# A change to a kernel

A Trainium2 kernel in raw Bass. Each change is traced through the code before it is run; then its result is given, and at the end why.

## The inputs

From the reference program:

~~~python
D_MODEL = 1024
BATCH = 1
SEQ = 1024
DEPTH = 1
CHUNK = 64
D_MIX = D_MODEL
W_GROUP = D_MIX // 4
GMLP_GROUPS = 4
GMLP_DG = W_GROUP // GMLP_GROUPS
GMLP_CHUNK = 128
DSA_HEADS = 4
DSA_HEAD_DIM = W_GROUP // DSA_HEADS
IDX_HEADS = 8
IDX_DIM = 32
DSA_TOPK = 256
DSA_QBLK = 128
POOL_GROUPS = 4
POOL_DG = W_GROUP // POOL_GROUPS
POOL_WINDOWS = (2, 4, 8, 16)
SWA_HEADS = 4
SWA_KV_HEADS = 2
SWA_HEAD_DIM = W_GROUP // SWA_HEADS
SWA_WINDOW = 128
REL_BUCKETS = 32
REL_MAX_DIST = 1024
D_FF = 2816
CONV_WIDTH = 3
EPS = 1e-6
NEG_INF = -1e30
IN_WIDTHS = (2 * W_GROUP,
             W_GROUP, W_GROUP, W_GROUP,
             IDX_HEADS * IDX_DIM, IDX_DIM, IDX_HEADS,
             W_GROUP,
             W_GROUP,
             SWA_KV_HEADS * SWA_HEAD_DIM,
             SWA_KV_HEADS * SWA_HEAD_DIM)
N_IN = (2 * W_GROUP + 3 * W_GROUP + IDX_HEADS * IDX_DIM + IDX_DIM + IDX_HEADS
        + W_GROUP + W_GROUP + 2 * SWA_KV_HEADS * SWA_HEAD_DIM)
def setup_inputs(seed: int = 0) -> dict:
    key = jax.random.key(seed)
    ks = jax.random.split(key, 20)
    def nrm(k, shape, s):
        return jax.random.normal(k, shape, jnp.float32) * s
    return {
        "x": nrm(ks[0], (BATCH, SEQ, D_MODEL), 1.0),
        "c": nrm(ks[1], (BATCH, D_MODEL), 1.0),
        "w_ada": nrm(ks[2], (DEPTH, D_MODEL, 6 * D_MODEL), 0.5 * D_MODEL ** -0.5),
        "b_ada": nrm(ks[3], (DEPTH, 6 * D_MODEL), 0.01),
        "norm1_g": 1.0 + nrm(ks[4], (DEPTH, D_MODEL), 0.02),
        "norm2_g": 1.0 + nrm(ks[5], (DEPTH, D_MODEL), 0.02),
        "w_in": nrm(ks[6], (DEPTH, D_MODEL, N_IN), D_MODEL ** -0.5),
        "gmlp_ws": nrm(ks[7], (DEPTH, GMLP_GROUPS, GMLP_CHUNK, GMLP_CHUNK), GMLP_CHUNK ** -0.5),
        "gmlp_bs": 1.0 + nrm(ks[8], (DEPTH, GMLP_GROUPS, GMLP_CHUNK), 0.02),
        "pool_w": nrm(ks[9], (DEPTH, POOL_GROUPS, POOL_DG, POOL_DG), POOL_DG ** -0.5),
        "pool_scale": 0.5 + nrm(ks[10], (DEPTH, W_GROUP), 0.1),
        "swa_sinks": nrm(ks[11], (DEPTH, SWA_HEADS), 0.5),
        "rel_bias": nrm(ks[12], (REL_BUCKETS, DSA_HEADS + SWA_HEADS), 0.5),
        "mix_out_g": 1.0 + nrm(ks[13], (DEPTH, D_MIX), 0.02),
        "w_out": nrm(ks[14], (DEPTH, D_MIX, D_MODEL), D_MIX ** -0.5),
        "ffn_w_up": nrm(ks[15], (DEPTH, D_MODEL, 2 * D_FF), D_MODEL ** -0.5),
        "ffn_conv_w": nrm(ks[16], (DEPTH, CONV_WIDTH, D_FF), CONV_WIDTH ** -0.5),
        "ffn_conv_b": nrm(ks[17], (DEPTH, D_FF), 0.01),
        "ffn_w_down": nrm(ks[18], (DEPTH, D_FF, D_MODEL), D_FF ** -0.5),
        "final_g": 1.0 + nrm(ks[19], (D_MODEL,), 0.02),
    }
def setup_inputs(seed=0):
    import zlib
    import numpy as np
    out = dict(_drawn_inputs(seed))
    spreads = {}
    factors = {'b_ada': 3.544,
     'norm1_g': 5.956,
     'norm2_g': 8.0,
     'gmlp_bs': 8.0,
     'swa_sinks': 8.0,
     'mix_out_g': 8.0,
     'ffn_conv_b': 8.0,
     'final_g': 2.83}
    for name, (base, spread) in spreads.items():
        noise = np.random.default_rng([zlib.crc32(name.encode()), seed]).standard_normal(out[name].shape)
        drawn = base * np.exp(spread * noise) if base else spread * noise
        out[name] = __import__('jax').numpy.asarray(drawn.astype(out[name].dtype))
    for name, factor in factors.items():
        out[name] = (out[name] * factor).astype(out[name].dtype)
    return out
~~~

## The kernel

This version passes the check below. Parts that the changes do not touch are left out, as marked.

~~~python
from contextlib import ExitStack
import numpy as np
import concourse.bass as bass
from concourse import mybir
F32 = mybir.dt.float32
F32R = mybir.dt.float32r
ALU = mybir.AluOpType
ACT = mybir.ActivationFunctionType
AX = mybir.AxisListType.X
P = 128
D = 1024
S = 1024
KD = D // P
NBLK = S // P
HALF = 512
HB = HALF // P
# ... lines 17 to 29 left out
U_QI, U_KIWI, U_Q, U_K, U_V, U_C, U_DQ, U_DK, U_DV, U_A = 0, 2, 3, 5, 7, 9, 11, 13, 14, 15
N_IN = 19
# ... lines 32 to 34 left out
N_UNITS = N_IN + N_HALF
WI_COL = 32
TOP_BLOCKS = range(2, NBLK)
LATE_BLOCKS = range(HB, NBLK)
# ... lines 39 to 48 left out
def build(nc, a, out):
    with ExitStack() as ctx:
# ... lines 51 to 54 left out
        RA, RB, RC, RD, RE, RG, RH = 0, 65536, 98304, 131072, 155648, 163840, 180736
# ... lines 56 to 93 left out
        cond = at("cond", [P, D], RB + 28672)
# ... lines 95 to 107 left out
        w_ada0 = at("w_ada0", [P, 2, 2, D], RD)
# ... lines 109 to 113 left out
        diag_y = at("diag_y", [P, 4, HB, P], RE)
# ... lines 115 to 130 left out
        ident = small("ident", [P, P])
# ... lines 132 to 143 left out
        ada = small("ada", [P, 48])
# ... lines 145 to 161 left out
        ps = ctx.enter_context(nc.psum_tensor("ps", [P, 8, 512], F32))
# ... lines 163 to 168 left out
        def backwards(ap):
            *dims, (step, n) = ap.ap
            return bass.AP(tensor=ap.tensor, offset=ap.offset + step * (n - 1), ap=[*dims, [-step, n]])
# ... lines 172 to 180 left out
        ada_summed = sem("ada_summed")
# ... lines 182 to 222 left out
        v_out = sem("v_out")
# ... lines 224 to 275 left out
        def link(eng, s, ins):
            chain[s.name] = chain.get(s.name, 0) + 1
            ins.then_inc(s, 1)
            eng.wait_ge(s, chain[s.name])
        def half_base(h):
            return N_IN + N_HALF * h
# ... lines 282 to 288 left out
        N_SEQ = N_IN + 2 * N_HALF
        N_FIRST = 4
        DOT_UNIT = 5
# ... lines 292 to 296 left out
        Y_BANKS = (0, 1, 6, 7)
        ADA_UNIT = 3
        EARLY = [b for b in TOP_BLOCKS if b not in LATE_BLOCKS]
        TOP_STEPS = N_IN - DOT_UNIT
        early_steps = {step: 2 if step < DOT_STEPS else 4 if step < DOT_STEPS + 2 else 3
                       for step in range(1, TOP_STEPS)}
        assert sum(early_steps.values()) == ROUNDS
        N1 = KD
        def w_of(n):
            at_ = {0: 0, 1: 1, N_FIRST: 2}.get(n)
# ... lines 307 to 309 left out
        def bank_of(n):
            return 2 * (n if n < N_FIRST else n % 2)
        def turned_through(I):
            return sum(-(-(J // HEADS + 1) // 4) for J in range(I + 1))
        def q_place(b):
            return 2 * (b // HB) + b % 2
# ... lines 316 to 325 left out
        def _(sp):
            sp.dma_start(cond[:], a["c"].partition_broadcast(P)).then_inc(c_loaded, 16)
# ... lines 328 to 330 left out
            for name, dst in (("b_ada", b_ada), ("norm_g", norm_g), ("ident", ident)):
                sp.dma_start(dst[:], a[name]).then_inc(first_params_loaded, 16)
            w = a["w"].rearrange("u p k c -> u p (k c)")
            def load(n):
                if n >= 2:
                    sp.wait_ge(w_lo_ready, n - 1)
                sp.dma_start(w_raw[:, n % 2], w[n]).then_inc(w_loaded[n % 2], 16)
            wa = a["w_ada"].rearrange("(c p) d -> p c d", p=P)
            def load_ada(i):
                if i >= 2:
                    sp.wait_ge(ada_summed, 2 * (i - 1))
                for j in range(2):
                    sp.dma_start(w_ada0[:, i % 2, j], wa[:, KD * j + i]).then_inc(ada_w_first[i], 16)
            load_ada(0)
            load_ada(1)
            load(0)
            load(1)
            sp.dma_start(rel[:], a["rel_bias"]).then_inc(rel_loaded, 16)
            sp.dma_start(onehot[:], a["onehot"]).then_inc(rel_loaded, 16)
            for name, dst in (("mix_g", mix_g), ("fin_g", fin_g), ("conv_w", conv_w), ("gm_b", gm_b),
                              ("ws_t", ws_t), ("pool_c", pool_c)):
                sp.dma_start(dst[:], a[name]).then_inc(params_loaded, 16)
            sp.dma_start(sinks[:], a["sinks"].partition_broadcast(P)).then_inc(params_loaded, 16)
            sp.dma_start(pool_s[:], a["pool_s"].partition_broadcast(P)).then_inc(params_loaded, 16)
            load_ada(2)
            load(2)
            load_ada(3)
            load(3)
            for i in range(4, KD):
                load_ada(i)
            load(4)
            load(5)
            sp.wait_ge(unit_done, 2)
            for n in range(ADA_UNIT, N_IN):
                if N_FIRST <= n < N_IN - 2:
                    load(n + 2)
                for c in (16 + 2 * (n - ADA_UNIT), 17 + 2 * (n - ADA_UNIT)):
                    if c >= 18:
                        sp.wait_ge(ada_rest_summed, c - 17)
                    sp.dma_start(w_ada1[:, c % 2], wa[:, c]).then_inc(ada_w_rest[c % 2], 16)
            load(N_IN)
            load(N_IN + 1)
            sp.wait_ge(ada_rest_summed, 32)
            sp.wait_ge(bias_row_stored, 16)
            sp.dma_start(swa_bias[:], bass.AP(tensor=f_dram, offset=HEADS * (S + P), ap=[[1, P], [S + P, HEADS], [1, 2 * P]])).then_inc(swa_table_loaded, 16)
            sp.dma_start(pool_w[:], a["pool_w"]).then_inc(pool_w_loaded, 16)
            sp.wait_ge(unit_done, N_IN)
            for b in range(2):
                load_queries(sp, b)
            for h in range(2):
                nb = half_base(h)
                with sp.Fori(1 - h, N_HALF // 2, 1) as i:
                    for j in range(2):
                        sp.wait_ge(w_lo_ready, nb + j - 1 + 2 * i)
                        sp.dma_start(w_raw[:, (nb + j) % 2], w[N_IN + j + 2 * i]
                                     ).then_inc(w_loaded[(nb + j) % 2], 16)
            for n in range(N_SEQ, N_SEQ + 2):
                sp.wait_ge(w_lo_ready, n - 1)
                sp.dma_start(w_raw[:, n % 2], w[0]).then_inc(w_loaded[n % 2], 16)
        @block.gpsimd
        def _(pool):
            def w_lo_unit(slot, ready, i=None):
                pool.wait_ge(w_hi_ready, ready)
                pool.tensor_tensor(r(w_lo[:, slot]), w_raw[:, slot], w_hi[:, slot],
                                   ALU.subtract).then_inc(w_lo_ready, 1)
            def lo(n):
                hi_t, lo_t = w_of(n)
# ... lines 398 to 401 left out
            def doubled(src, win, dst, row):
                plink(pool.tensor_tensor(dst[row:P, 2 * win - 1:], src[row:P, 2 * win - 1:],
                                         src[row:P, win - 1:16 + S - win], ALU.add))
            def pool_out(tile, row, sums, win):
                rows = slice(row, row + 64)
                plink(pool.tensor_tensor(sums[rows, 16:32], sums[rows, 16:32], pool_c[rows, tile], ALU.mult))
                plink(pool.tensor_scalar(sums[rows, 32:], sums[rows, 32:], 1.0 / win, None, ALU.mult))
# ... lines 409 to 412 left out
            for n in range(N_FIRST):
# ... lines 414 to 416 left out
            pool.wait_ge(w_lo_ready, N_FIRST)
            pool.memset(ws_t[64:128, :, 0:64], 0.0).then_inc(consts_set, 1)
            pool.wait_ge(consts_set, 4)
            lo(N_FIRST)
            def ada_products(n):
                for c in (16 + 2 * (n - ADA_UNIT), 17 + 2 * (n - ADA_UNIT)):
                    pool.wait_ge(ada_w_rest[c % 2], 16 * (n - ADA_UNIT + 1))
                    t = w_ada1[:, c % 2]
                    pool.tensor_tensor(t, t, cond[:], ALU.mult).then_inc(ada_weighted, 1)
# ... lines 426 to 430 left out
            ada_products(ADA_UNIT)
            query_key_lo(U_Q)
            for n in range(N_FIRST, N_IN):
# ... lines 434 to 464 left out
            pool.wait_ge(unit_done, N_IN)
            sink_column(0)
            sink_column(1)
            lo(N_IN + 1)
# ... lines 469 to 471 left out
            def masked_bias(I):
# ... lines 473 to 475 left out
                pool.tensor_tensor(bias_m[:, I % 2, 0:P * (b + 1)],
                                   backwards((bias_1 if b >= HB else bias_0)[:, hd, 0:P * (b + 1)]),
                                   score[:, SC[b]:SC[b] + P * (b + 1)], ALU.add).then_inc(bias_and_mask, 1)
            for b in range(NBLK):
# ... lines 480 to 485 left out
                pool.tensor_tensor(gm_sq[:, b % 2], vn[:, b], vn[:, b], ALU.mult).then_inc(ln_centred, 1)
# ... lines 487 to 489 left out
            for h in range(2):
# ... lines 491 to 497 left out
                for I in range(HEADS * max(2, HB * h) + 2 * h, HEADS * HB * (h + 1)):
                    masked_bias(I)
                pairs(nb, N_OUT // 2)
                for g, nf, nu, nd, f0 in group_bases(h):
# ... lines 502 to 509 left out
                    if h == 0 and g == 2:
                        tables_ready(1)
                        for I in range(HEADS * HB, HEADS * HB + 2):
# ... lines 513 to 515 left out
        def _(act):
            def split_hi(slot, ready_sem, ready, used):
# ... lines 518 to 520 left out
                act.activation(r(w_hi[:, slot]), w_raw[:, slot], ACT.Copy).then_inc(w_hi_ready, 1)
            def hi(n):
                rs, rv = raw_ready(n)
                act.wait_ge(rs, rv)
                if n > N_FIRST:
                    act.wait_ge(unit_done, n - 1)
                act.activation(r(w_of(n)[0]), w_raw[:, n % 2], ACT.Copy).then_inc(w_hi_ready, 1)
            def hi_in(n, i, step=2):
                rs, rv = raw_ready(n)
                split_hi(n % 2, rs, rv + 8 * step * i, n - 1 + step * i)
            act.wait_ge(c_loaded, 16)
            act.activation(cond[:], cond[:], ACT.Silu).then_inc(cond_ready, 1)
            for n in range(KD):
                act.wait_ge(x_loaded[n // 2], 16)
                if n >= 2:
                    act.wait_ge(squares_added, n - 1)
                act.activation(sq_x[:, n % 2], x_sb[:, n], ACT.Square, scale=D ** -0.5).then_inc(squares_ready, 1)
            def root(m, bank, blocks=HB):
                act.wait_ge(mean_square, m + 1)
                act.activation(root_s[:, 0:blocks], ps[:, bank, 0:blocks], ACT.Sqrt, bias=eps[:]).then_inc(root_ready, 1)
            root(0, 4, NBLK)
            hi(0)
# ... lines 543 to 554 stand in the diff
                    act.activation(r(hi_t(g)), tmp[:, g % 2], ACT.Identity, bias=bias(g)).then_inc(norm_hi, 1)
            def h_tile(g):
                act.wait_ge(norm_scaled, g + 1)
                act.activation(r(h_hi[:, g]), h_t[:, g % 2], ACT.Identity, bias=mod[:, g:g + 1]).then_inc(norm_hi, 1)
            h_tile(0)
            hi(3)
            for g in range(1, KD):
                h_tile(g)
            act.wait_ge(bias_row_stored, 16)
            hi(N_FIRST)
            def relus(quad):
                for i in range(4 * quad, 4 * quad + 4):
                    n = DOTS[i][2]
                    act.wait_ge(dots_done, i + 1)
                    act.activation(ps[:, 4 + i % 4, 0:n], ps[:, 4 + i % 4, 0:n], ACT.Relu,
                                   scale=IDX_DIM ** -0.5).then_inc(relu_ready, 1)
                b = DOTS[i][0]
                if b + 2 < NBLK and DOTS[i + 1][0] != b:
                    stack_queries(b + 2)
            def v_evac(g):
# ... lines 575 to 581 stand in the diff
                                  qi_dram.ap()[part].rearrange("h d s -> d h s")[:, :, P * b:P * b + P]
                                  ).then_inc(qi_loaded[b % 2], 16)
            def evac(n):
                act.wait_ge(unit_done, n + 1)
                src = ps[:, bank_of(n):bank_of(n) + 2].rearrange("p b c -> p (b c)")
                f = ACT.Copy
                if n == U_KIWI:
                    for j in range(2):
                        act.activation(r(ki_st[IDX_DIM * j:IDX_DIM * j + IDX_DIM]), src[0:IDX_DIM], ACT.Copy)
                    dst = kiwi[:]
                elif n < U_KIWI:
                    dst = r(qi_hi[:, n])
                elif n < U_V:
                    if n > U_Q:
                        act.wait_ge(qk_lo_ready, n - U_Q)
                    dst = qk_f[:]
                elif n < U_C:
                    dst = stage[n - U_V][:]
                elif n < U_DQ:
                    dst = zc[n - U_C][:, 16:]
                elif n < U_DK:
                    dst = dq[:, n - U_DQ]
                elif n == U_DK:
                    dst = dk[:]
                elif n == U_DV:
                    dst = stage[2][:]
                else:
                    dst, f = za_t[:, n - U_A], ACT.Gelu_apprx_tanh
                act.activation(dst, src, f).then_inc(unit_out, 1)
                if U_Q <= n < U_V:
                    act.wait_ge(unit_out, n + 1)
                    if n > U_Q:
                        act.wait_ge(qk_stored, 32 * (n - U_Q))
                    act.activation(r(qk_hi[:]), qk_f[:], ACT.Copy).then_inc(qk_hi_ready, 1)
            def ada_sums(n):
                for c in (16 + 2 * (n - ADA_UNIT), 17 + 2 * (n - ADA_UNIT)):
                    act.wait_ge(ada_weighted, c - 15)
                    t = w_ada1[:, c % 2]
                    act.activation(t, t, ACT.Copy, accum_out=ada[:, c:c + 1]).then_inc(ada_rest_summed, 1)
            def store_index_queries(n):
                act.wait_ge(unit_out, n + 1)
                act.wait_ge(qi_lo_ready, n + 1)
                for part, t in enumerate((qi_hi, qi_lo)):
                    act.dma_start(qi_dram.ap()[part, 4 * n:4 * n + 4].rearrange("h d s -> (h d) s"),
                                  t[:, n]).then_inc(qi_stored, 16)
            evac(0)
            evac(1)
            store_index_queries(0)
            evac(U_KIWI)
            store_index_queries(1)
            evac(U_Q)
            hi(N_FIRST + 1)
# ... lines 634 to 640 stand in the diff
                step = n - DOT_UNIT
                if 0 <= step < DOT_STEPS:
                    relus(2 * step)
                if U_Q < n <= U_V:
                    act.wait_ge(qk_lo_ready, n - U_Q)
                    for part, t in enumerate((qk_hi, qk_lo)):
                        act.dma_start(qk_dram.ap()[part, 2 * (n - 1 - U_Q):2 * (n - U_Q)].rearrange("h d s -> (h d) s"),
                                      t[:]).then_inc(qk_stored, 16)
                if n == U_V + 1:
                    act.wait_ge(qk_stored, 128)
# ... lines 651 to 666 stand in the diff
            hi(N_IN + 1)
            act.dma_start(bias_0[:], bias_rows).then_inc(table_loaded, 16)
            for b in range(NBLK):
                c0 = P if b == 0 else 0
                act.wait_ge(swa_max, b + 1)
                lg = logit[:, b % 2]
                for h in range(HEADS):
                    act.activation(lg[:, h, c0:], lg[:, h, c0:], ACT.Exp, bias=sm_neg[:, b % 3, h:h + 1],
                                   accum_out=sm_sum[:, b % 3, h:h + 1]).then_inc(swa_exp, 1)
                for j in range(2):
                    act.wait_ge(swa_turned, 2 * b + j + 1)
                    if b >= 2 and j == 0:
                        act.wait_ge(swa_product, b - 1)
                    src = ps[:, 6 if j == 0 else 1].rearrange("p (h c) -> p h c", h=4)
                    if c0:
                        act.activation(p_t[:, b % 2, 4 * j + 1:4 * j + 4:2], src[:, 1::2], ACT.Copy).then_inc(swa_probs, 1)
                    else:
                        act.activation(p_t[:, b % 2, 4 * j:4 * j + 4], src, ACT.Copy).then_inc(swa_probs, 1)
            act.wait_ge(ln_var_ready, NBLK)
            act.activation(st2[:, 0:32], st[:, 0:32], ACT.Sqrt, bias=eps[:], scale=1.0 / 64).then_inc(ln_root_ready, 1)
            n_pt = [0]
            for h in range(2):
                nb = half_base(h)
                def exps(i):
                    b = HB * h + i // 2
                    for e in range(2):
# ... lines 693 to 696 left out
                        act.activation(lg, lg, ACT.Exp, bias=sm_neg[:, b % 2, hd:hd + 1],
                                       accum_out=sm_sum[:, b % 2, hd:hd + 1]).then_inc(dsa_exp, 1)
                def probs_back(i):
                    b = HB * h + i // 2
                    for e in range(2):
                        I = HEADS * b + 2 * (i % 2) + e
                        for t in range(0, b + 1, 4):
# ... lines 704 to 707 left out
                            act.activation(p_t[:, I % 2, t:t + m],
                                           ps[:, 6 if n_pt[0] % 2 == 0 else 1].rearrange("p (h c) -> p h c", h=4)[:, 0:m],
                                           ACT.Copy).then_inc(dsa_probs, 1)
                            n_pt[0] += 1
                def y_squares(b):
# ... lines 713 to 719 left out
                    for m in range(4):
                        at_ = 4 * (b % HB) + m
                        act.activation(junk[:, m], y[:, b, W * m:W * m + W], ACT.Square,
                                       accum_out=st[:, at_:at_ + 1]).then_inc(y_squares_ready, 1)
# ... lines 724 to 731 left out
                for i in range(2 * HB):
                    probs_back(i)
                    if i in (0, 2):
                        b = HB * h + i // 2
# ... lines 736 to 739 left out
                    if i % 2 == 0 and i > 0:
                        y_squares(HB * h + i // 2 - 1)
                    if i + 1 < 2 * HB:
                        exps(i + 1)
                y_squares(HB * h + HB - 1)
# ... lines 745 to 751 left out
                for g in range(KD):
                    act.wait_ge(y_turned, KD * h + g + 1)
                    act.activation(r(y_hi[:, g]), ps[:, Y_BANKS[g % 4]], ACT.Copy, scale=mix_g[:, g:g + 1]).then_inc(norm_hi, 1)
# ... lines 755 to 772 left out
                for g, nf, nu, nd, f0 in group_bases(h):
                    F = 2 + NF * h + f0
                    with act.Fori(0, nf // 2, 1) as i:
                        for u in range(2):
# ... lines 777 to 779 left out
                            act.activation(conv_in[:, u, 0:2], halo[:, f0 + u + 2 * i], ACT.Copy).then_inc(halo_in, 1)
# ... lines 781 to 783 left out
                            act.activation(conv_in[:, u, 2:], ps[:, u], ACT.Copy)
                            act.activation(halo[:, f0 + u + 2 * i], ps[:, u, HALF - 2:], ACT.Copy).then_inc(conv_in_ready, 1)
# ... lines 786 to 788 left out
                            act.wait_ge(act_ready, f + 1)
                            act.activation(r(act_hi[:, u + 2 * i]), act_f[:, u], ACT.Copy).then_inc(act_hi_ready, 1)
                    if h == 0 and g == 2:
                        for b in range(HB, HB + 2):
                            load_queries(act, b)
                    column_loop(nd, J + 8 + 8 * g, s0 if g == 2 else 0)
            root(4, FIN_BANK)
            results(1)
            act.wait_ge(out_stored, 16 * 2 * KD)
        @block.vector
        def _(dve):
            def vlink(ins):
                link(dve, dve_chain, ins)
            def add_squares(n0, count, ring, acc):
                for n in range(n0, n0 + count):
                    dve.wait_ge(squares_ready, n + 1)
                    dve.tensor_tensor(acc, acc, ring[:, n % 2], ALU.add).then_inc(squares_added, 1)
                    dve.wait_ge(squares_added, n + 1)
            def root(m, diag, blocks=HB):
                dve.wait_ge(root_ready, m + 1)
                vlink(dve.reciprocal(root_r[:, 0:blocks], root_s[:, 0:blocks]))
                dve.tensor_tensor(diag.rearrange("p (t c) -> p t c", c=P),
# ... lines 811 to 822 stand in the diff
                vlink(dve.scalar_tensor_tensor(out=scale_g[:, 0, i:i + 1], in0=ada[:, KD + i:KD + i + 1],
                                               scalar=b_scale[:, i:i + 1], in1=norm_g[:, 0, i:i + 1],
                                               op0=ALU.add, op1=ALU.mult))
            def scaled(i):
                if i >= 2:
                    dve.wait_ge(norm_lo, i - 1)
                    dve.wait_ge(norm_hi, i - 1)
                dve.scalar_tensor_tensor(out=h_t[:, i % 2], in0=x_sb[:, i], scalar=scale_g[:, 0, i:i + 1], in1=rms_x[:],
                                         op0=ALU.mult, op1=ALU.mult).then_inc(norm_scaled, 1)
            def rest(i):
                dve.wait_ge(norm_hi, i + 1)
                dve.scalar_tensor_tensor(out=r(h_lo[:, i]), in0=h_t[:, i % 2], scalar=mod[:, i:i + 1], in1=h_hi[:, i],
                                         op0=ALU.add, op1=ALU.subtract).then_inc(norm_lo, 1)
            vlink(dve.memset(sum_x[:], 0.0))
            add_squares(0, KD, sq_x, sum_x[:])
# ... lines 838 to 856 stand in the diff
                    dve.wait_ge(norm_lo, n0)
                make(0).then_inc(norm_scaled, 1)
                for g in range(count):
                    if g + 1 < count:
                        if g >= 1:
                            dve.wait_ge(norm_lo, n0 + g)
                        make(g + 1).then_inc(norm_scaled, 1)
                    dve.wait_ge(norm_hi, n0 + g + 1)
                    lo_, hi_ = lo_t(g)
                    dve.scalar_tensor_tensor(out=r(lo_), in0=tmp[:, g % 2], scalar=shift(g), in1=hi_,
                                             op0=ALU.add, op1=ALU.subtract).then_inc(norm_lo, 1)
            for n in range(2):
                dve.wait_ge(unit_out, n + 1)
                dve.tensor_tensor(r(qi_lo[:, n]), ps[:, 2 * n:2 * n + 2].rearrange("p b c -> p (b c)"), qi_hi[:, n],
                                  ALU.subtract).then_inc(qi_lo_ready, 1)
            dve.wait_ge(unit_out, U_KIWI + 1)
            dve.tensor_tensor(r(ki_st[2 * IDX_DIM:]), ps[0:IDX_DIM, bank_of(U_KIWI):bank_of(U_KIWI) + 2].rearrange("p b c -> p (b c)"),
                              ki_st[0:IDX_DIM], ALU.subtract).then_inc(ki_lo_ready, 1)
            dve.wait_ge(wi_turned, 1)
            dve.tensor_scalar(wis[:], ps[:, 6, 0:48].rearrange("p (b h) -> p b h", b=6), IDX_HEADS ** -0.5, None,
                              ALU.mult).then_inc(wi_scaled, 1)
            dve.wait_ge(wi_scaled, 1)
            def accumulate(quad):
                for i in range(4 * quad, 4 * quad + 4):
                    b, k0, n, h = DOTS[i]
                    dst = score[:, SC[b] + k0:SC[b] + k0 + n]
                    wgt = wis[:, b - 2, h:h + 1]
                    dve.wait_ge(relu_ready, i + 1)
                    if h == 0:
                        dve.tensor_scalar(dst, ps[:, 4 + i % 4, 0:n], wgt, None, ALU.mult).then_inc(scores_added, 1)
                    else:
                        dve.wait_ge(scores_added, i)
                        dve.scalar_tensor_tensor(out=dst, in0=ps[:, 4 + i % 4, 0:n], scalar=wgt, in1=dst,
                                                 op0=ALU.mult, op1=ALU.add).then_inc(scores_added, 1)
# ... lines 891 to 909 left out
            def mask_of(b):
                vlink(dve.tensor_scalar(sc_of(b), sc_of(b), TAKEN_BELOW, NEG, ALU.is_gt, ALU.mult))
            taken = 0
            for step in range(TOP_STEPS):
                if step < DOT_STEPS:
                    accumulate(2 * step)
                    accumulate(2 * step + 1)
                if step in early_steps:
                    with dve.Fori(0, early_steps[step], 1) as i:
                        top_round(EARLY, len(EARLY) * (taken + i))
                    taken += early_steps[step]
# ... lines 921 to 925 left out
            vlink(dve.tensor_tensor(mod[:, 16:48], ada[:, 16:48], b_ada[:, 16:48], ALU.add))
            vlink(dve.tensor_scalar(scale_g[:, 1], mod[:, 4 * KD:5 * KD], 1.0, None, ALU.add))
            dve.tensor_tensor(scale_g[:, 1], scale_g[:, 1], norm_g[:, 1], ALU.mult).then_inc(mod_ready, 1)
            def by_group(ap):
                return ap.rearrange("p (g c) -> p g c", c=64)
            def ln_mean(b):
# ... lines 932 to 934 left out
                dve.tensor_scalar(mean, mean, 1.0 / 64, None, ALU.mult).then_inc(ln_mean_ready, 1)
# ... lines 936 to 942 left out
            def swa_softmax(b):
                c0 = P if b == 0 else 0
                lg = logit[:, b % 2]
                src = ps[:, 4 - 2 * (b % 2):6 - 2 * (b % 2)].rearrange("p a (h c) -> p (a h) c", h=2)
# ... lines 947 to 949 left out
                vlink(dve.scalar_tensor_tensor(out=lg[:, :, c0:2 * P], in0=src[:, :, c0:], scalar=HD ** -0.5,
                                               in1=backwards(swa_bias[:, :, 0:2 * P - c0]), op0=ALU.mult, op1=ALU.add))
                dve.wait_ge(sink_ready, b + 1)
                vlink(dve.tensor_reduce(sm_max[:, b % 3], lg[:, :, c0:], AX, ALU.max))
                dve.tensor_scalar(sm_neg[:, b % 3], sm_max[:, b % 3], -1.0, None, ALU.mult).then_inc(swa_max, 1)
            def swa_out(b):
# ... lines 956 to 958 left out
                dve.tensor_tensor(y[:, b, 3 * W:].rearrange("p (h c) -> p h c", h=HEADS),
                                  ps[:, 7 if b % 2 == 0 else 0, 0:W].rearrange("p (h c) -> p h c", h=HEADS),
                                  sm_rec[:, b % 3].unsqueeze(2).to_broadcast([P, HEADS, HD]),
                                  ALU.mult).then_inc(swa_out_ready, 1)
# ... lines 963 to 965 left out
            for q4 in range(4):
                ins = dve.tensor_tensor(y[:, 2 * q4:2 * q4 + 2, 2 * W:3 * W],
                                        ps[:, POOL_BANKS[q4]].rearrange("p (b c) -> p b c", b=2),
                                        pool_s[:].unsqueeze(1).to_broadcast([P, 2, W]), ALU.mult)
# ... lines 970 to 979 left out
            def gmlp_outputs():
# ... lines 981 to 983 left out
                dve.tensor_tensor(vg, vg, st3[:, 0:32].unsqueeze(2).to_broadcast([P, 4 * NBLK, 64]),
                                  ALU.mult).then_inc(vn_ready, 1)
                for g in range(4):
                    cols = slice(64 * g, 64 * g + 64)
                    dve.wait_ge(gate_done, g + 1)
                    dve.scalar_tensor_tensor(out=y[:, :, cols],
                                             in0=ps[:, GATE_BANKS[g]].rearrange("p (b c) -> p b c", b=NBLK),
                                             scalar=gm_b[:, g:g + 1], in1=gm[:, :, cols],
                                             op0=ALU.add, op1=ALU.mult).then_inc(gmlp_out, 1)
# ... lines 993 to 995 left out
            for h in range(2):
# ... lines 997 to 1002 left out
                def soft(i):
                    b = HB * h + i // 2
                    n = P * (b + 1)
                    for e in range(2):
# ... lines 1007 to 1016 left out
                        dve.scalar_tensor_tensor(out=logit4[:, I % 4, 0:n],
                                                 in0=ps[:, 2 + 2 * e:4 + 2 * e].rearrange("p a c -> p (a c)")[:, 0:n],
                                                 scalar=HD ** -0.5, in1=bias,
                                                 op0=ALU.mult, op1=ALU.add).then_inc(dsa_biased, 1)
                    for e in range(2):
# ... lines 1022 to 1025 left out
                        dve.tensor_scalar(sm_neg[:, b % 2, hd:hd + 1], sm_max[:, b % 2, hd:hd + 1], -1.0, None,
                                          ALU.mult).then_inc(dsa_max, 1)
                def final_norm(hh):
                    for g in range(KD):
                        dve.scalar_tensor_tensor(out=fin_o[:, g], in0=x2[:, g], scalar=fin_g[:, g:g + 1],
                                                 in1=ps[:, FIN_BANK], op0=ALU.mult, op1=ALU.mult).then_inc(final_ready, 1)
# ... lines 1032 to 1040 left out
                for i in range(2 * HB):
                    if i + 2 < 2 * HB:
                        soft(i + 2)
                    if i % 2 == 1:
                        b = HB * h + i // 2
# ... lines 1046 to 1048 left out
                        dve.tensor_tensor(y[:, b, W:2 * W].rearrange("p (h c) -> p h c", h=HEADS),
                                          ps[:, 7 if b % 2 == 0 else 0, 0:W].rearrange("p (h c) -> p h c", h=HEADS),
                                          sm_rec[:, b % 2].unsqueeze(2).to_broadcast([P, HEADS, HD]),
                                          ALU.mult).then_inc(dsa_out_ready, 1)
                dve.wait_ge(y_root_ready, h + 1)
                vlink(dve.reciprocal(st3[:, 0:16], st2[:, 0:16]))
                for m_ in range(4):
                    dve.tensor_tensor(diag_y[:, m_], ident[:].unsqueeze(1).to_broadcast([P, HB, P]),
                                      st3[:, 0:16].rearrange("p (t m) -> p m t", m=4)[:, m_].unsqueeze(2)
                                      .to_broadcast([P, HB, P]), ALU.mult).then_inc(y_diag_ready, 1)
                n0, s0 = N1 + 16 * h, 2 * KD + 16 * h
                for g in range(KD):
                    dve.wait_ge(norm_hi, n0 + g + 1)
                    dve.scalar_tensor_tensor(out=r(y_lo[:, g]), in0=ps[:, Y_BANKS[g % 4]], scalar=mix_g[:, g:g + 1],
                                             in1=y_hi[:, g], op0=ALU.mult, op1=ALU.subtract).then_inc(norm_lo, 1)
                def column_loop(base, gate, q0, beside=lambda i: None, i0=0, i1=KD // 2, sums=True):
                    if q0 and sums:
                        vlink(dve.memset(sum2[:], 0.0))
                    with dve.Fori(i0, i1, 1) as i:
                        for j in range(2):
                            dve.wait_ge(unit_done, base + j + 1 + 2 * i)
                            o = x2[:, j + 2 * i]
                            dve.scalar_tensor_tensor(out=o, in0=ps[:, 2 + j], scalar=mod[:, bass.ds(gate + j + 2 * i, 1)],
                                                     in1=o, op0=ALU.mult, op1=ALU.add).then_inc(residual_added, 1)
# ... lines 1073 to 1076 left out
                        beside(i)
# ... lines 1078 to 1086 left out
                split_tiles(N1 + KD * h, n0 + KD, KD,
                            lambda g: dve.scalar_tensor_tensor(out=h2_t[:, g % 2], in0=x2[:, g],
                                                               scalar=scale_g[:, 1, g:g + 1], in1=ps[:, 6],
                                                               op0=ALU.mult, op1=ALU.mult),
                            h2_t, lambda g: (h2_lo[:, g], h2_hi[:, g]),
                            lambda g: mod[:, 3 * KD + g:3 * KD + g + 1])
                for g, nf, nu, nd, f0 in group_bases(h):
                    F = 2 + NF * h + f0
                    with dve.Fori(0, nf // 2, 1) as i:
                        for u in range(2):
# ... lines 1097 to 1099 left out
                            dve.scalar_tensor_tensor(out=conv_t[:, u], in0=conv_in[:, u, 1:HALF + 1],
                                                     scalar=conv_w[:, f0 + u + 2 * i, 1:2], in1=conv_t[:, u],
                                                     op0=ALU.mult, op1=ALU.add).then_inc(conv_tap_added, 1)
                            dve.wait_ge(conv_tap_added, f + 1)
                            dve.scalar_tensor_tensor(out=conv_t[:, u], in0=conv_in[:, u, 0:HALF],
                                                     scalar=conv_w[:, f0 + u + 2 * i, 0:1], in1=conv_t[:, u],
                                                     op0=ALU.mult, op1=ALU.add).then_inc(conv_done, 1)
# ... lines 1107 to 1112 left out
                            dve.tensor_tensor(act_f[:, u], conv_t[:, u], ps[:, 4 + u], ALU.mult).then_inc(act_ready, 1)
# ... lines 1114 to 1118 left out
                    beside = lambda i: top_round(LATE_BLOCKS, R0 + m * rounds[0] + m * i)
                    if h == 0 and g < 2:
                        column_loop(nd, 5 * KD, q0, beside)
# ... lines 1122 to 1136 left out
        def _(pe):
# ... lines 1138 to 1140 left out
            def over_features(m, count, bank, sums, diag, blocks=HB):
# ... lines 1142 to 1146 left out
                for i in range(blocks // HB):
# ... lines 1148 to 1156 left out
            def first_units():
                for kk in range(KD):
                    pe.wait_ge(norm_lo, kk + 1)
                    for n in range(N_FIRST):
                        if kk == 0:
                            pe.wait_ge(w_lo_ready, n + 1)
                        hi_t, lo_t = w_of(n)
                        for bank, xh, xl in in_parts(n):
                            pe.matmul(ps[:, bank], r(hi_t[:, kk]), r(xh(kk)), start=(kk == 0), stop=False)
                            pe.matmul(ps[:, bank], r(hi_t[:, kk]), r(xl(kk)), start=False, stop=False)
                        for bank, xh, xl in in_parts(n):
                            mm = pe.matmul(ps[:, bank], r(lo_t[:, kk]), r(xh(kk)), start=False, stop=(kk == KD - 1))
                        if kk == KD - 1:
                            mm.then_inc(unit_done, 1)
            def gemm(slot, nk, parts, ready, *waits, tiles=None, beside=None, first=None):
# ... lines 1172 to 1175 left out
                for kk in range(nk):
                    last_k = kk == nk - 1
                    if tiles:
                        pe.wait_ge(*tiles(kk))
                    for bank, xh, xl in parts:
                        pe.matmul(ps[:, bank], r(hi_t[:, kk]), r(xh(kk)), start=(kk == 0), stop=False)
                        pe.matmul(ps[:, bank], r(hi_t[:, kk]), r(xl(kk)), start=False, stop=False)
                    for bank, xh, xl in parts:
                        mm = pe.matmul(ps[:, bank], r(lo_t[:, kk]), r(xh(kk)), start=False, stop=last_k)
                    if beside and not last_k:
                        beside(kk)
                mm.then_inc(unit_done, 1)
            def in_parts(n):
                return [(bank_of(n) + i,
                         lambda kk, i=i: h_hi[:, kk, HALF * i:HALF * i + HALF],
                         lambda kk, i=i: h_lo[:, kk, HALF * i:HALF * i + HALF]) for i in range(2)]
            def dots(quad):
                if quad == 0:
                    pe.wait_ge(wi_scaled, 1)
                    pe.wait_ge(ki_lo_ready, 1)
                b = DOTS[4 * quad][0]
                pe.wait_ge(qi_loaded[b % 2], 48 * (b // 2))
                for i in range(4 * quad, 4 * quad + 4):
                    b, k0, n, h = DOTS[i]
                    if i >= 4:
                        pe.wait_ge(scores_added, i - 3)
# ... lines 1202 to 1212 stand in the diff
                if n == DOT_UNIT:
                    pe.wait_ge(unit_out, N_FIRST)
                    for b in TOP_BLOCKS:
                        mm = pe.matmul(ps[:, 6, 8 * (b - 2):8 * (b - 2) + 8], kiwi[:, P * b:P * b + P],
                                       ident[:, WI_COL:WI_COL + IDX_HEADS], start=True, stop=True)
                    mm.then_inc(wi_turned, 1)
# ... lines 1219 to 1225 stand in the diff
                    pe.wait_ge(unit_out, U_V + 2)
                    for g in range(4):
                        v_turn(g, stage[g // 2])
                if n == U_A + 1:
                    pe.wait_ge(unit_out, U_DV + 1)
                    for g in range(4, 6):
                        v_turn(g, stage[2])
            pe.wait_ge(unit_out, N_IN)
            for b in range(NBLK):
                if b >= 2:
                    pe.wait_ge(gm_out, b - 1)
                for t in range(4):
                    tr = pe.transpose(ps[:, 4 + b % 2, P * t:P * t + P], za_t[:, t, P * b:P * b + P], ident[:])
                tr.then_inc(gm_turned, 1)
            pe.wait_ge(v_out, 6)
            pe.wait_ge(gm_out, NBLK)
            pe.wait_ge(mod_ready, 1)
            def swa_logits(b):
                c0 = P if b == 0 else 0
                if b >= 2:
                    pe.wait_ge(swa_max, b - 1)
                bank = 4 - 2 * (b % 2)
# ... lines 1248 to 1274 left out
            for b in range(NBLK):
# ... lines 1276 to 1281 left out
                for j in range(2):
# ... lines 1283 to 1286 left out
                    for hh in range(2):
                        for c in ([1] if b == 0 else [0, 1]):
                            at_ = P * (2 * hh + c)
                            tr = pe.transpose(ps[:, 6 if j == 0 else 1, at_:at_ + P],
                                              lg[:, 2 * j + hh, P * c:P * c + P], ident[:])
                    tr.then_inc(swa_turned, 1)
# ... lines 1293 to 1305 left out
            for h in range(2):
                def logits(i):
                    b, t = HB * h + i // 2, i % 2
# ... lines 1309 to 1331 left out
                for i in range(2 * HB):
                    b = HB * h + i // 2
                    turned = []
                    for e in range(2):
                        I = HEADS * b + 2 * (i % 2) + e
                        pe.wait_ge(dsa_exp, I + 1)
                        for t0 in range(0, b + 1, 4):
                            if n_pt[0] >= 2:
                                pe.wait_ge(dsa_probs, n_pt[0] - 1)
                            for t in range(t0, min(t0 + 4, b + 1)):
                                tr = pe.transpose(ps[:, 6 if n_pt[0] % 2 == 0 else 1, P * (t - t0):P * (t - t0) + P],
                                                  logit4[:, I % 4, P * t:P * t + P], ident[:])
                            tr.then_inc(dsa_turned, 1)
                            n_pt[0] += 1
                        turned.append(n_pt[0])
                    if i + 2 < 2 * HB:
                        logits(i + 2)
                    for e in range(2):
# ... lines 1350 to 1354 left out
                        if hd == 0 and b == HB + 1:
# ... lines 1356 to 1360 left out
                pe.wait_ge(dsa_out_ready, HB * (h + 1))
                n0, s0 = N1 + 16 * h, 2 * KD + 16 * h
                for g in range(KD):
# ... lines 1364 to 1366 left out
                    for t in range(4):
                        tr = pe.matmul(ps[:, Y_BANKS[g % 4], P * t:P * t + P], y[:, HB * h + t, P * g:P * g + P],
                                       diag_y[:, g // 2, t], start=True, stop=True)
                    tr.then_inc(y_turned, 1)
# ... lines 1371 to 1377 left out
                column_loop(nb, J, KD, lambda kk: y_hi[:, kk], lambda kk: y_lo[:, kk],
                            tiles=lambda kk: (norm_lo, n0 + kk + 1))
                over_features(1 + 2 * h, s0, 6, sum2, diag2)
                for g, nf, nu, nd, f0 in group_bases(h):
                    F = 2 + NF * h + f0
                    with pe.Fori(0, nf // 2, 1) as i:
                        for u in range(2):
                            f = F + u + 2 * i
                            for j, bank, signal in ((0, u, conv_in_ready), (1, 4 + u, act_ready)):
                                gemm((nu + j) % 2, KD, [(bank, lambda kk: h2_hi[:, kk], lambda kk: h2_lo[:, kk])],
                                     nu + j + 1 + 2 * u + 4 * i, (signal, f - 1),
                                     tiles=(lambda kk: (norm_lo, n0 + KD + kk + 1)) if (g, u, j) == (0, 0, 0) else None)
                    J += KD
                    column_loop(nd, J, nf, lambda kk: act_hi[:, kk], lambda kk: act_lo[:, kk],
                                tiles=lambda kk: (act_lo_ready, F + kk + 1))
# ... lines 1393 to 1438 left out
def kernel(x, c, w_ada, b_ada, norm1_g, norm2_g, w_in, gmlp_ws, gmlp_bs, pool_w, pool_scale,
# ... lines 1440 to 1445 left out
    arrays = {
# ... lines 1447 to 1454 left out
        "ident": np.eye(P, dtype=np.float32),
# ... lines 1456 to 1473 left out
~~~

## The check

Each version is built for the chip and then run in the instruction-level simulator with its race detector on. The run must end, and the outputs must be finite and agree with the reference within bounds. A version can fail by a data race, a semaphore race, a deadlock, NaN or inf, wrong values, a read of memory that it has not written, or a refusal by the build. The simulator fills memory that was never written with NaN and refuses most reads of bytes that still belong to an earlier tile.

## Change 1, to the kernel above

~~~diff
--- before.py
+++ after.py
@@ -543,12 +543,12 @@
             hi(1)
             act.wait_ge(rms_spread, 1)
             act.activation(rms_x[:], ps[:, 4:6].rearrange("p b c -> p (b c)"), ACT.Copy).then_inc(rms_kept, 1)
-            hi(2)
             act.wait_ge(bias_row_made, 1)
             act.activation(fbias[:].rearrange("p (a b) -> p a b", a=3), ps[0:8, 0:3, 0:384],
                            ACT.Copy).then_inc(bias_row_out, 1)
             act.wait_ge(bias_row_out, 1)
             act.dma_start(f_dram.ap(), fbias[:]).then_inc(bias_row_stored, 16)
+            hi(2)
             def split_tiles(t0, n0, count, tmp, hi_t, bias):
                 for g in range(count):
                     act.wait_ge(norm_scaled, t0 + g + 1)
@@ -575,7 +575,7 @@
                 act.wait_ge(v_turned, g + 1)
                 col, blk = g // 2, HB * (g % 2)
                 dst = v[:, blk:blk + HB, P * col:P * col + P] if col < 2 else dv[:, blk:blk + HB]
-                act.activation(dst, ps[:, 6].rearrange("p (b c) -> p b c", b=HB), ACT.Copy).then_inc(v_out, 1)
+                act.activation(dst, ps[:, 4 + g % 4].rearrange("p (b c) -> p b c", b=HB), ACT.Copy).then_inc(v_out, 1)
             def stack_queries(b):
                 for j, part in enumerate((0, 1, 0)):
                     act.dma_start(qi_st[IDX_DIM * j:IDX_DIM * j + IDX_DIM, b % 2],
@@ -634,7 +634,6 @@
             act.wait_ge(qi_stored, 64)
             for b in TOP_BLOCKS[:2]:
                 stack_queries(b)
-            ada_sums(ADA_UNIT)
             for n in range(N_FIRST, N_IN):
                 if n > N_FIRST:
                     hi(n + 1)
@@ -651,16 +650,17 @@
                     for part in range(2):
                         act.dma_start(k_st[HD * part:HD * part + HD],
                                       qk_dram.ap()[part, HEADS:].rearrange("h d s -> d h s")).then_inc(k_loaded, 16)
+                ada_sums(n - 1)
                 evac(n)
                 if 0 <= step < DOT_STEPS:
                     relus(2 * step + 1)
-                ada_sums(n)
                 if n == U_A:
                     for g in range(4):
                         v_evac(g)
                 if n == U_A + 1:
                     for g in range(4, 6):
                         v_evac(g)
+            ada_sums(N_IN - 1)
             for b in range(NBLK):
                 act.wait_ge(gm_turned, b + 1)
                 act.activation(gm[:, b], ps[:, 4 + b % 2], ACT.Copy).then_inc(gm_out, 1)
@@ -811,12 +811,11 @@
                                   ident[:].unsqueeze(1).to_broadcast([P, blocks, P]),
                                   root_r[:, 0:blocks].unsqueeze(2).to_broadcast([P, blocks, P]),
                                   ALU.mult).then_inc(diag_ready, 1)
-            def ada_tiles(i):
+            def ada_tile(i, j):
                 dve.wait_ge(ada_w_first[i], 32)
-                for j in range(2):
-                    t, c = w_ada0[:, i % 2, j], KD * j + i
-                    dve.scalar_tensor_tensor(out=t, in0=t, scalar=1.0, in1=cond[:], op0=ALU.mult, op1=ALU.mult,
-                                             accum_out=ada[:, c:c + 1]).then_inc(ada_summed, 1)
+                t, c = w_ada0[:, i % 2, j], KD * j + i
+                dve.scalar_tensor_tensor(out=t, in0=t, scalar=1.0, in1=cond[:], op0=ALU.mult, op1=ALU.mult,
+                                         accum_out=ada[:, c:c + 1]).then_inc(ada_summed, 1)
             def shift_scale(i):
                 dve.wait_ge(ada_summed, 2 * i + 2)
                 dve.tensor_tensor(mod[:, i:i + 1], ada[:, i:i + 1], b_ada[:, i:i + 1], ALU.add)
@@ -838,19 +837,23 @@
             dve.wait_ge(first_params_loaded, 16 * 3)
             vlink(dve.tensor_scalar(b_scale[:], b_ada[:, KD:2 * KD], 1.0, None, ALU.add))
             dve.wait_ge(cond_ready, 1)
+            ada_tile(0, 0)
+            ada_tile(0, 1)
             root(0, diag_x[:], NBLK)
-            ada_tiles(0)
-            ada_tiles(1)
+            ada_tile(1, 0)
+            ada_tile(1, 1)
             shift_scale(0)
             dve.wait_ge(rms_kept, 1)
             scaled(0)
             for i in range(KD):
                 if i + 2 < KD:
-                    ada_tiles(i + 2)
+                    ada_tile(i + 2, 0)
+                rest(i)
+                if i + 2 < KD:
+                    ada_tile(i + 2, 1)
                 if i + 1 < KD:
                     shift_scale(i + 1)
                     scaled(i + 1)
-                rest(i)
             dve.wait_ge(params_loaded, 16 * 8)
             def split_tiles(t0, n0, count, make, tmp, lo_t, shift):
                 if n0:
@@ -1202,11 +1205,11 @@
                     pe.matmul(ps[:, 4 + i % 4, 0:n], r(qi_st[:, b % 2, h]), r(ki_st[:, k0:k0 + n]),
                               start=True, stop=True).then_inc(dots_done, 1)
             def v_turn(g, src):
-                if g > 0:
-                    pe.wait_ge(v_out, g)
+                if g >= 4:
+                    pe.wait_ge(v_out, g - 3)
                 for t in range(HB):
                     blk = HB * (g % 2) + t
-                    tr = pe.transpose(ps[:, 6, P * t:P * t + P], src[:, P * blk:P * blk + P], ident[:])
+                    tr = pe.transpose(ps[:, 4 + g % 4, P * t:P * t + P], src[:, P * blk:P * blk + P], ident[:])
                 tr.then_inc(v_turned, 1)
             first_units()
             for n in range(N_FIRST, N_IN):
@@ -1219,7 +1222,7 @@
                 step = n - DOT_UNIT
                 gemm(n % 2, KD, in_parts(n), n + 1, (unit_out, n - 3 if n < N_FIRST + 2 else n - 1),
                      *([(qi_lo_ready, n - 3)] if n < N_FIRST + 2 else []),
-                     beside=(lambda kk: {2: lambda: dots(2 * step), 6: lambda: dots(2 * step + 1)}.get(kk, int)())
+                     beside=(lambda kk: {5 if step == 0 else 2: lambda: dots(2 * step), 6: lambda: dots(2 * step + 1)}.get(kk, int)())
                      if 0 <= step < DOT_STEPS else None, first=w_of(n))
                 if n == U_A:
                     pe.wait_ge(scores_added, len(DOTS))
~~~

### Trace

1. Hunks in order.
 - ACT: `hi(2)` moves below the bias-row copy and store (w_hi_ready, w_raw slot 0, fbias, ps banks 0-2).
 - ACT `v_evac`: source bank 6 becomes `4 + g % 4`.
 - ACT: `ada_sums(ADA_UNIT)` before the loop is removed. `ada_sums(n - 1)` goes before `evac(n)`, and `ada_sums(N_IN - 1)` follows the loop (ada_weighted, ada_rest_summed, w_ada1).
 - DVE: `ada_tiles(i)` splits into `ada_tile(i, j)`. Tiles (0,0) and (0,1) precede `root(0)`, and `rest(i)` now sits between the two halves of tile i+2.
 - PE `v_turn`: bank `4 + g % 4`, with wait `v_out >= g - 3` from g = 4.
 - PE `beside`: at step 0, `dots(0)` moves from kk 2 to kk 5.

2. `hi(2)`. Is the w_hi_ready count still tied to the right unit? ACT still issues hi(0), hi(1), hi(2), hi(3), so value 3 still means unit 2. hi(2) needs raw unit 2. SP issues `load_ada(2)` (ada_summed >= 2) and then `load(2)` (w_lo_ready >= 1). Neither wait depends on the bias row, and `rel` and `onehot` are queued before both. The asynchronous store reads fbias while hi(2) writes its w_hi tile. Had these overlapped, the earlier version, with hi(2) ahead of the fbias copy, would have destroyed unit 2's high part before first_units read it, so they are disjoint. hi(4), with its special place, still waits bias_row_stored. The PE lines producing bias_row_made and the Pool lines 414-416 are left out; nothing printed makes the bias row depend on unit 2.

3. DVE start. `ada_tile(0, 0)` waits ada_w_first[0] >= 32, and both halves come from `load_ada(0)`, which has no wait. cond_ready is waited first. Both halves increment ada_summed to 2. Then root(0) waits root_ready, which ACT gives from mean_square, independent of ada. PE receives diag_ready later but surely. Tiles (1,0) and (1,1) bring the count to 4, and `shift_scale(0)` needs 2.

4. DVE loop against ACT and SP: can `rest(i)` before the second half form a cycle?
 - i = 0: tile(2,0) needs load_ada(2), which needs ada_summed 2, met. rest(0) needs norm_hi 1 from h_tile(0), which needs norm_scaled 1 (scaled(0), issued) and hi(2) before it on ACT. hi(2) needs load(2), which SP reaches after load_ada(2). Closed. tile(2,1) gives ada_summed 6.
 - i = 1: tile(3,0) needs load_ada(3), threshold 4, met. rest(1) needs norm_hi 2; h_tile(1) stands after hi(3), which needs load(3), with w_lo_ready 2 from units 0 and 1. Met.
 - i = 2: tile(4,0) needs load_ada(4), threshold 6, met at i = 0.
 - i = 5: tile(7,0) needs load_ada(7), threshold 12, reached by tile(5,1) at i = 3.
 - i = 7: only rest(7).
 The ada_summed order is unchanged, so SP's `2 * (i - 1)` still means both halves of slot i % 2 are finished.

5. DVE buffers. h_t has two slots. scaled(i+1) waits norm_lo i and norm_hi i, covering tile i-1 in the same slot. rest(i) reads h_t slot i % 2 and mod[:, i], whose write precedes the vlinked scale_g write in shift_scale(i). The next scaled goes to the other slot. No order is lost.

6. ada_sums, first trip. At n = 4 ACT waits qk_lo_ready >= 1, stores, then runs ada_sums(3): c = 16, 17 wait ada_weighted 1, 2. Pool runs ada_products(3) and query_key_lo(3) before its loop, so both are met. SP at n = 4 wants ada_rest_summed 1 and 2 for c = 18, 19. Its load(6) precedes that and needs w_lo_ready 5, which is lo(4) ahead of Pool's loop.

7. Middle trip, n = 9. ACT: hi(10) needs load(10), issued by SP at its n = 8 ahead of that trip's ada waits. SP's preceding trip needs sums through unit 6, done at ACT n = 7. relus(8) needs dots(8) in gemm(9), which needs lo(9); hi(9) was issued at ACT n = 8. ada_sums(8) needs c = 26, 27 weighted. SP loaded them after ada_rest_summed 9 and 10, which are ada_sums(7) at ACT n = 8. dots(9) at kk 6 needs scores from relus(8), before ada_sums(8). Would Pool's hidden loop body need something of ACT trip 9 before ada_products(8)? The old ada_sums(8), inside ACT trip 8, already demanded that those products finish without trip 9. That closes the hidden order.

8. Last trip. ada_sums(17) precedes evac(18), and ada_sums(18) afterwards waits ada_weighted 31, 32. All 32 sums occur, c = 16 to 47. In the old text ada_sums(18) also followed evac(18), so the point where w_ada1 becomes free is unchanged.

9. dots(0) at kk 5. The dictionary has keys 5 and 6 at step 0, and `beside` runs for kk 0 to 6, so both quads run once. ACT's relus(0) waits dots_done 1 to 4, and no PE wait between kk 2 and 5 needs those relus. dots(1) waits scores_added 1 to 4, supplied through relus(0), which needs only dots(0). Other steps keep kk 2.

10. v_turn banks: do the dots still own 4-7? There are 10 chunks times 8 heads, 80 dots, 20 quads, 10 steps, at n = 5 to 14. At n = 15 PE waits `scores_added` >= len(DOTS), so DVE has read the last relu result of every bank. gemm(15) uses banks 2, 3 and gemm(16) uses 0, 1, outside 4-7. g = 0..3 fill banks 4, 5, 6, 7, each 4 x 128 fp32 = 2 KiB, one bank. g = 4 waits v_out 1 (bank 4 read), and g = 5 waits v_out 2 (bank 5 read). v_evac(g) waits v_turned g+1 and reads the matching bank. Here, where both cover all 128 partitions, ACT and PE may run side by side only in different banks.

11. Next users. The gm transposes write banks 4 and 5, now last read by v_evac(4) and v_evac(5), with no v_out wait before them. `pe.wait_ge(unit_out, N_IN)` stands there. Increment 19 comes from evac(18), queued on ACT two trips after v_evac(5). The Trainium skill's TensorE page calls ACT strict FIFO, so that increment follows those reads. Banks 6 and 7 are next taken after `v_out >= 6`. Stage tiles are read by the same transposes after the same unit_out waits.

12. Operands: the ACT PSUM reads and fp32 transposes keep their shapes. The accumulating DVE instruction is unchanged apart from position. No operand becomes illegal.

13. Weighing. No printed line gives a cycle, race or wrong value. The riskiest new access is the gm transpose into banks 4 and 5 after v_evac(4) and (5), closed by `pe.wait_ge(unit_out, N_IN)`. Remaining doubt lies in unprinted PE bias-row and Pool lines. The forecast is that the version passes.

Verdict before the run: it passes the check (chance of passing: 87 in 100).

### Result

The version deadlocked.

~~~text
DeadlockException: Deadlock detected!
simulate(): machine quiescent with 55 timeline(s) still parked — deadlock:
  core 0 I-1531: parked on SemWait { wait: SyncWait { sync_type: semaphore, id: 141, ant_name: Some("w_loaded_1"), wait_mode: sem_ge_imm, wait_value: Some(160), wait_reg: None }, receive_overhead_ns: 4 }
  core 0 I-293: parked on SemWait { wait: SyncWait { sync_type: semaphore, id: 122, ant_name: Some("ada_rest_summed"), wait_mode: sem_ge_imm, wait_value: Some(29), wait_reg: None }, receive_overhead_ns: 0 }
  core 0 I-3746: parked on SemWait { wait: SyncWait { sync_type: semaphore, id: 122, ant_name: Some("ada_rest_summed"), wait_mode: sem_ge_imm, wait_value: Some(32), wait_reg: None }, receive_overhead_ns: 7 }
  core 0 I-527: parked on SemWait { wait: SyncWait { sync_type: semaphore, id: 142, ant_name: Some("w_hi_ready"), wait_mode: sem_ge_imm, wait_value: Some(20), wait_reg: None }, receive_overhead_ns: 35 }
[cut]
~~~

## Trying a fix

The printed part of the message, which is cut, shows two sides of a cycle. `w_loaded_1` at 160 is ACT's `hi(19)`: unit 19 is the tenth odd unit, 16 each. `ada_rest_summed` at 29 is SP's wait for c = 46 in trip n = 18. SP's last in-loop load is `load(18)` at n = 16; `load(N_IN)` stands after the loop. Sum 29 is c = 44, in `ada_sums(17)`, which the change moved into ACT's trip 18, behind `hi(19)`. Each queue waits for the other. In the old text `ada_sums(17)` ended trip 17. A repair can queue load 19 ahead of that SP wait, or put the sum ahead of `hi(19)`. Extending SP's in-loop loads by one unit keeps the changed ACT order. Earlier trips already have their loads.

~~~diff
--- before.py
+++ after.py
@@ -363,5 +363,5 @@
             sp.wait_ge(unit_done, 2)
             for n in range(ADA_UNIT, N_IN):
-                if N_FIRST <= n < N_IN - 2:
+                if N_FIRST <= n < N_IN - 1:
                     load(n + 2)
                 for c in (16 + 2 * (n - ADA_UNIT), 17 + 2 * (n - ADA_UNIT)):
@@ -369,5 +369,4 @@
                         sp.wait_ge(ada_rest_summed, c - 17)
                     sp.dma_start(w_ada1[:, c % 2], wa[:, c]).then_inc(ada_w_rest[c % 2], 16)
-            load(N_IN)
             load(N_IN + 1)
             sp.wait_ge(ada_rest_summed, 32)
~~~

Unit 19 is now loaded at SP's n = 17, after `w_lo_ready` 18, the same two-unit lead as earlier trips. `hi(19)` can then finish, `ada_sums(17)` reaches 30, and SP completes its loop. Each unit is still loaded once, so the counts stay. The new risk is that lo(17) depends in Pool's left-out loop on c = 44, but earlier trips already run with the same lead. A later fault hidden by the deadlock remains possible. Chance of passing: 91 in 100.

The patched version passed the check.

The run confirms that queueing unit 19's load at SP's n = 17 removes the cycle; the patched version was not run on a chip. The patch cures the fault and adds no wait. The change's order on ACT stays whole. The forecast's risk about lo(17) and c = 44 was a guess at Pool's left-out loop, and the run did not bear it out. `load(N_IN + 1)` can stay after the loop, since ACT's `hi(N_IN + 1)` also follows its own.

## Why change 1 failed

The deciding rule comes from the code: waits in two in-order instruction streams must not form a cycle, whatever the order within each stream. Before the change, each trip of ACT's loop ran its own unit's sums, so `ada_sums(17)` stood ahead of `hi(19)` and SP could leave its loop before ACT asked for unit 19. The Trainium skill's hang page lists an unsatisfiable set of semaphore waits as a hang cause, so a chip would hang too (not run).

The trace in hindsight. Step 8 is where the fault was missed. "ada_sums(17) precedes evac(18)" is true, but the step started after `hi(n + 1)` and never asked where unit 19 comes from. Its claim that the point where `w_ada1` becomes free is unchanged holds only for the last use of the tile. Only `ada_sums(18)` kept its place; c = 46 reuses the slot of c = 44, whose sum moved a trip later.

Step 7 traced n = 9, where `load(10)` does stand ahead of SP's waits in trip 8, and that pattern was taken to hold to the end. The printed guard `n < N_IN - 2` ends it. Writing out trip 18 on both engines would have shown it.

Step 2 closed the `fbias` overlap by relying on the earlier kernel's success rather than on addresses. Step 13's "No printed line gives a cycle" is false: printed SP and ACT lines form one.

To carry over. When a semaphore increment moves later, behind another wait on its engine, trace what that wait needs in the first, middle and last trips on both engines, including loads that the producer's guard defers until after its loop.
